# A change to a kernel

A Trainium2 kernel in raw Bass. Each change is traced through the code before it is run; then its result is given, and at the end why.

## The inputs

From the reference program:

~~~python
D_MODEL = 1024
BATCH = 1
SEQ = 512
DEPTH = 1
PLE_DIM = 256
D_RG = D_MODEL // 2
RG_BLOCKS = 8
RG_BLOCK = D_RG // RG_BLOCKS
CONV_WIDTH = 4
RG_C = 8.0
D_HG = D_MODEL // 2
HG_HEAD_DIM = 128
HG_HEADS = D_HG // HG_HEAD_DIM
HG_CHUNK = 64
D_MIX = D_RG + D_HG
D_IN = 2 * D_RG + 4 * D_HG
EPS = 1e-6
DEPTH_2 = 4
CTX_LEN = 256
GRID_W = 64
N_MIXERS = 3
N_CONV_LAYERS = (DEPTH_2 + 2) // N_MIXERS
N_RWKV_LAYERS = (DEPTH_2 + 1) // N_MIXERS
N_ATTN_LAYERS = DEPTH_2 // N_MIXERS
CONV_WIDTH_2 = 31
RWKV_HEAD = 64
RWKV_HEADS = D_MODEL // RWKV_HEAD
DECAY_LORA = 64
ICLR_LORA = 64
ATTN_HEAD = 128
ATTN_Q_HEADS = D_MODEL // 64
ATTN_KV_HEADS = ATTN_Q_HEADS // 2
ATTN_GROUP = ATTN_Q_HEADS // ATTN_KV_HEADS
ATTN_QW = ATTN_Q_HEADS * ATTN_HEAD
ATTN_KVW = ATTN_KV_HEADS * ATTN_HEAD
Q_BLOCK = 128
ROPE_THETA = 10000.0
AXIS_DIM = ATTN_HEAD // 2
NORM_EPS = 1e-6
LN_EPS = 1e-5
GN_EPS = 64e-5
_drawn_inputs = setup_inputs
def setup_inputs(seed=0):
    out = dict(first_inputs(seed))
    for name, value in second_inputs(seed + 1).items():
        if name != "x":
            out[name + "_2"] = value
    return out
def setup_inputs(seed=0):
    import zlib
    import numpy as np
    out = dict(_drawn_inputs(seed))
    spreads = {}
    factors = {'conv_b': 2.735,
     'rg_ba': 8.0,
     'rg_bx': 6.442,
     'hg_lb': 8.0,
     'ple_norm_w': 2.824,
     'b_ple_gate': 2.79,
     'norm_g_2': 2.88,
     'conv_db_2': 4.808,
     'conv_ln_g_2': 5.447,
     'conv_ln_b_2': 6.332,
     'rwkv_w1_2': 8.0,
     'rwkv_w2_2': 8.0,
     'rwkv_a0_2': 3.354,
     'rwkv_a1_2': 2.955,
     'rwkv_a2_2': 2.873,
     'rwkv_ln_g_2': 8.0,
     'rwkv_ln_b_2': 8.0,
     'attn_q_g_2': 8.0,
     'attn_k_g_2': 8.0,
     'final_g_2': 2.864}
    for name, (base, spread) in spreads.items():
        noise = np.random.default_rng([zlib.crc32(name.encode()), seed]).standard_normal(out[name].shape)
        drawn = base * np.exp(spread * noise) if base else spread * noise
        out[name] = jnp.asarray(drawn.astype(out[name].dtype))
    for name, factor in factors.items():
        out[name] = (out[name] * factor).astype(out[name].dtype)
    return out
~~~

## The kernel

This version passes the check below. Parts that the changes do not touch are left out, as marked.

~~~python
from contextlib import ExitStack
import numpy as np
import concourse.bass as bass
from concourse import mybir
P = 128
D = 1024
DT = D // P
TX, TC = 512, 256
TT = TX + TC
CH = 64
NCX, NCC = TX // CH, TC // CH
NSTEP = NCX + NCC
# ... lines 13 to 28 left out
def vector_table():
# ... lines 30 to 36 left out
             ("final_g_2", 8)]
    table, at = {}, 0
    for name, n in sizes:
        table[name] = (at, n)
        at += n
    return table, at
# ... lines 43 to 49 stand in the diff
    out = np.zeros((P, NCONST), np.float32)
    i, j = np.arange(P)[:, None], np.arange(P)[None, :]
    def put(name, a):
        out[:, CT[name][0]:CT[name][0] + CT[name][1]] = a
    put("ident", i == j)
    put("ones", np.ones((P, P)))
# ... lines 56 to 64 stand in the diff
    put("wkv_mask", np.concatenate(w, 1))
    return out
def rope_tables():
    row = np.repeat(np.arange(TX // 64), 64).astype(np.float32)
    col = (np.arange(TX) % 64).astype(np.float32)
    inv = (1.0 / (np.float32(10000.0) ** (np.arange(0, 64, 2, dtype=np.float32) / np.float32(64)))).astype(np.float32)
    ang = np.concatenate([inv[:, None] * row[None]] * 2 + [inv[:, None] * col[None]] * 2, 0).astype(np.float32)
    return np.concatenate([np.cos(ang), np.sin(ang)], 1).astype(np.float32)
def weight_plan():
    plan, start = [], {}
    def stage(name, body, mod=None):
        start[name] = len(plan)
        for n, b in enumerate(body):
# ... lines 78 to 144 left out
class Chain:
    def __init__(self, sem):
        self.sem, self.n, self.base = sem, 0, 0
    def inc(self, ins):
        self.n += 1
        ins.then_inc(self.sem, 1)
    def wait(self, eng):
        eng.wait_ge(self.sem, self.base + self.n)
    def link(self, eng, ins):
        self.inc(ins)
        self.wait(eng)
def two_blocks(nc, xT, pT, ctxT, vectors, consts, rope, weights, outT):
# ... lines 157 to 165 left out
    with ctx:
# ... lines 167 to 169 left out
        CON = ap(sb("con", [P, NCONST]))
# ... lines 171 to 173 left out
        TINY = ap(sb("tiny", [P, 128]))
# ... lines 175 to 177 left out
        PS = ap(ctx.enter_context(nc.psum_tensor("ps", [P, 4096], F32)))
# ... lines 179 to 193 left out
        def C(name, k=0, n=None):
            a = CT[name][0] + k
            return CON[:, a:a + (CT[name][1] if n is None else n)]
# ... lines 197 to 217 left out
        def carve():
            at = [0]
            area, room = AREA["a"], AREA["room"]
            def take(*shape):
                n = int(np.prod(shape))
                a = area[:, at[0]:at[0] + n]
                at[0] += n
                assert at[0] <= room, (at[0], room)
                if len(shape) == 1:
                    return a
                names_ = "abcd"[:len(shape)]
                kw = {c: s for c, s in zip(names_, shape)}
                return a.rearrange(f"p ({' '.join(names_)}) -> p {' '.join(names_)}", **kw)
            return take
        def dlink(ins):
            dve_chain.link(nc.vector, ins)
# ... lines 234 to 237 left out
        def vtt(o, a, b, op=ALU.mult):
            return nc.vector.tensor_tensor(o, a, b, op)
# ... lines 240 to 245 left out
        def act(o, a, f, **kw):
            return nc.scalar.activation(o, a, f, **kw)
        def mm(o, l, r, start=True, stop=True):
            return nc.tensor.matmul(o, l, r, start=start, stop=stop)
# ... lines 250 to 268 left out
        def round_block(a, upto):
            while done["round"] < upto:
# ... lines 271 to 274 left out
                act(PARTS["W"][:, j % 2, 0, :], RINGT[:, s, :], ACT.Copy).then_inc(rounded, 1)
# ... lines 276 to 299 left out
        def split_tiles(src, width, limit, area=None):
            base = next_use("split", len(src))
            Hh, Hl = (PARTS["H"][:, e] for e in range(2)) if area is None else area
            with nc.Block() as block:
                @block.scalar
                def _(a):
                    for k, x_ in enumerate(src):
                        act(Hh[:, k, 0:width], x_[:, 0:width], ACT.Copy).then_inc(split_hi, 1)
# ... lines 308 to 322 left out
        EPSC = {}
        for n, e in enumerate((EPS, LN_EPS, GN_EPS, 1e-12)):
            EPSC[e] = TINY[:, n:n + 1]
        def norm_stats(src, width, ones_name, scale, eps, rstd, sq, psum):
            n = len(src)
            base = next_use("norm", n)
            with nc.Block() as block:
# ... lines 330 to 340 left out
                def _(pe):
                    for k in range(n):
                        pe.wait_ge(sq_ready, base + k + 1)
                        product(psum, C(ones_name), sq[k % 2], width, k == 0, k == n - 1).then_inc(sq_used, 1)
        def layer_input(layer, T_, width, sq, rst, limit, keep=None):
# ... lines 346 to 351 left out
            with nc.Block() as block:
# ... lines 353 to 365 left out
                def _(a_):
                    for n, (k, a, b, c) in enumerate(tiles):
                        a_.wait_ge(in_scaled, base + n + 1)
                        if keep is None:
                            act(Hh[:, k, a:b], T_[:, k, a:b], ACT.Identity, bias=MODL[:, layer, k, c:c + 1]).then_inc(in_hi, 1)
# ... lines 371 to 378 left out
        with nc.Block() as block:
            @block.sync
            def _(sp):
                sp.dma_start(VEC, vectors).then_inc(loads, 16)
                sp.dma_start(X[:, :, 0:TX], xT.rearrange("(k p) t -> p k t", p=P)).then_inc(loads, 16)
                sp.dma_start(CON, consts).then_inc(loads, 16)
# ... lines 385 to 396 left out
        with nc.Block() as block:
# ... lines 398 to 400 left out
            def _(v):
# ... lines 402 to 409 left out
                E_ = TINY[:, 56:60]
# ... lines 411 to 433 left out
        take = carve()
# ... lines 435 to 451 left out
        with nc.Block() as block:
# ... lines 453 to 456 left out
            def _(pe):
                for m in range(24):
                    if m >= 2:
                        pe.wait_ge(bank_free, m - 1)
                    bank = PS[:, (m % 2) * 512:(m % 2) * 512 + 512]
# ... lines 462 to 469 left out
                            last = nc.tensor.transpose(PS[:, o + t * P:o + t * P + P], RAW[:, m - 17, t * P:t * P + P], C("ident"))
# ... lines 471 to 482 left out
            def _(a):
                for m in range(24):
                    round_block(a, m + 3)
                    a.wait_ge(blocks_done, PSTART["in1"] + m + 1)
                    bank = PS[:, (m % 2) * 512:(m % 2) * 512 + 512]
# ... lines 488 to 492 left out
                    act(o, i_, ACT.Copy).then_inc(bank_free, 1)
        xc_ready = sem("xc_ready")
        gates_done, rg_done = sem("gates_done"), sem("rg_done")
        with nc.Block() as block:
# ... lines 497 to 511 left out
            def _(pe):
                s = R.take_direct(pe)
                for m in range(4):
                    pe.wait_ge(xc_ready, m + 1)
                    for g in range(2):
                        bank = 2 * (m % 2) + g
# ... lines 518 to 524 left out
            def _(a):
# ... lines 526 to 528 left out
                for m in range(4):
                    for g in range(2):
                        a.wait_ge(rg_done, 2 * m + g + 1)
                        bank = 2 * (m % 2) + g
                        act((RG, IG)[g][:, m, :], PS[:, bank * 512:bank * 512 + 512], ACT.Sigmoid,
                            bias=V(("rg_ba", "rg_bx")[g], m)).then_inc(gates_done, 1)
        tanh_ready, root_asked, root_ready = sem("tanh_ready"), sem("root_asked"), sem("root_ready")
        with nc.Block() as block:
# ... lines 537 to 545 left out
            def _(v):
                for m in range(4):
                    v.wait_ge(tanh_ready, m + 1)
                    dlink(vtt(RG[:, m, :], AG[:, m, :], AG[:, m, :]))
                    stt(TH[:, m, :], RG[:, m, :], 1.0, TH[:, m, :], ALU.add, ALU.mult).then_inc(root_asked, 1)
# ... lines 551 to 583 left out
        with nc.Block() as block:
# ... lines 585 to 592 left out
            def _(v):
                v.wait_ge(eb_ready, 2)
                dlink(nc.vector.tensor_copy(BL, b4[:, :, CH - 1:CH]))
                vtt(b4, BL.broadcast_to([P, 32, CH]), b4, ALU.subtract).then_inc(db_ready, 1)
# ... lines 597 to 603 left out
        with nc.Block() as block:
# ... lines 605 to 614 left out
                        last = nc.tensor.transpose(PS[:, o:o + P], KD[:, h, u * P:u * P + P], C("ident"))
# ... lines 616 to 623 left out
            def _(a):
                for h in range(4):
                    a.wait_ge(kt_done, h + 1)
                    o = 2048 + (h % 2) * 512
                    act(KT[:, h, :], PS[:, o:o + 512], ACT.Copy).then_inc(kt_read, 1)
# ... lines 629 to 667 left out
        with nc.Block() as block:
# ... lines 669 to 675 left out
            def _(pe):
                pe.wait_ge(osq_ready, 1)
                for h in range(4):
                    mm(PS[:, h * 512:h * 512 + 512], C("ones"), osq[:, h, :]).then_inc(osum, 1)
# ... lines 680 to 687 left out
        def plain_split(src, width):
            def high(a, base, base_low):
                for k, x_ in enumerate(src):
                    act(PARTS["H"][:, 0, k, 0:width], x_[:, 0:width], ACT.Copy).then_inc(split_hi, 1)
# ... lines 692 to 696 left out
        def add_products(stage, width, gate, ahead=2, split=None):
# ... lines 698 to 702 left out
            with nc.Block() as block:
# ... lines 704 to 723 left out
                def _(v):
                    if split:
                        split[1](v, base_hi, base_low)
                    for m in range(DT):
                        v.wait_ge(blocks_done, PSTART[stage] + m + 1)
                        for a, b, c in halves:
# ... lines 730 to 732 left out
                            else:
                                stt(X[:, m, a:b], p, gate(m, c), X[:, m, a:b], ALU.mult, ALU.add).then_inc(freed_add, 1)
        add_products("out1", TX, None)
        take = carve()
# ... lines 737 to 755 left out
        with nc.Block() as block:
# ... lines 757 to 781 left out
            def _(a):
                for m in range(DT):
                    round_block(a, PSTART["gate1"] + m + 3)
                    a.wait_ge(blocks_done, PSTART["gate1"] + m + 1)
                    act(GT[:, m, :], PS[:, (m % 2) * 512:(m % 2) * 512 + 512], ACT.Sigmoid, bias=V("b_ple_gate", m)).then_inc(g_read, 1)
# ... lines 787 to 801 left out
        def conv_layer(layer, j_, width, next_mod):
# ... lines 803 to 850 left out
            with nc.Block() as block:
# ... lines 852 to 864 left out
                def _(a):
                    for m in range(DT):
# ... lines 867 to 871 left out
                        act(sa[:, m % 2, 0:width], PS[:, 0:width], ACT.Copy).then_inc(a_read, 1)
# ... lines 873 to 888 left out
                def _(g):
                    plink(nc.gpsimd.memset(YP, 0.0))
                    for m in range(DT):
# ... lines 892 to 902 left out
                        for (a, b, c) in halves:
                            nc.gpsimd.tensor_tensor(YP[:, m % 2, yoff[c]:yoff[c] + b - a], sa[:, m % 2, a:b], sb_[:, m % 2, a:b], ALU.mult).then_inc(s_free, 1)
# ... lines 905 to 928 left out
            with nc.Block() as block:
# ... lines 930 to 935 left out
                def _(a):
                    a.wait_ge(z_summed, 1)
                    act(ME[:, 0:width], PS[:, 0:width], ACT.Copy, scale=1.0 / D).then_inc(centred, 1)
# ... lines 939 to 949 left out
            def silu_and_high(a, base, base_low):
                for k in range(DT + 1):
                    if k < DT:
                        a.wait_ge(scaled, k + 1)
                        act(Z[:, k, 0:width], Z[:, k, 0:width], ACT.Silu, scale=V("conv_ln_g_2", j_ * DT + k),
                            bias=V("conv_ln_b_2", j_ * DT + k)).then_inc(silued, 1)
                    if k >= 1:
                        a.wait_ge(gated_, k)
                        act(Hh[:, k - 1, 0:width], Z[:, k - 1, 0:width], ACT.Copy).then_inc(split_hi, 1)
# ... lines 959 to 971 left out
        take = carve()
# ... lines 973 to 997 left out
        with nc.Block() as block:
# ... lines 999 to 1002 left out
            def _(v):
                for n, (mu, _g) in enumerate(groups):
                    for k in range(DT):
                        for a, b, c in HALF:
                            stt(LF[:, k, a:b], XX[:, k, a:b], V("rwkv_mu_2", mu * DT + k),
                                HP[:, k, hoff[c]:hoff[c] + b - a], ALU.mult, ALU.add).then_inc(l_ready, 1)
# ... lines 1009 to 1042 left out
            def _(a):
                taken = PSTART["lora"]
                def split_input(e):
                    for k in range(DT):
# ... lines 1047 to 1051 left out
                        act(PARTS["H"][:, 0, k, :], LF[:, k, :], ACT.Copy).then_inc(hi_ready, 1)
                split_input(0)
                e = 1
                for n, (kind, q, m) in enumerate(seq):
# ... lines 1056 to 1063 left out
                    if kind == "lora":
                        act((TW, TA)[q], src, (ACT.Tanh, ACT.Copy)[q]).then_inc(ev, 1)
# ... lines 1066 to 1069 left out
                    if kind in "wa":
                        ins = act(STG[:, sl, :], src, ACT.Sigmoid, bias=V({"w": "rwkv_w0_2", "a": "rwkv_a0_2"}[kind], q * DT + m))
                        at = (4 if kind == "w" else 6) + q
                    else:
                        ins = act(STG[:, sl, :], src, ACT.Silu if kind == "g" else ACT.Copy)
                        at = q
                    ins.then_inc(ev, 1)
                    a.wait_ge(ev, n + 1)
                    a.dma_start(rwkv_dram[m, at], STG[:, sl, :]).then_inc(slot_stored[sl], 16)
# ... lines 1079 to 1082 left out
                    sp.wait_ge(slot_stored[sl], 16 * ((NO - 2) // 4))
                sp.dma_start(x_dram, X.rearrange("p k t -> p (k t)")).then_inc(stores, 16)
                sp.wait_ge(stores, 16)
            @block.vector
            def _(v):
                mod_finish(2)
# ... lines 1089 to 1095 stand in the diff
        AR = [take(NSTEP, 2, CH) for _ in range(2)]
        EBC = [take(NSTEP) for _ in range(2)]
        BK = take(NSTEP, 2, CH)
        VS = take(TT + 2 * CH)
        BON, BONV, GATE = take(TT), take(TT), take(TT)
        O2 = take(2, TT)
        KK, A_, B_, C_, D_, E_, F_ = (take(TT) for _ in range(7))
        OS = take(TT)
        ST = take(2, CH)
        RS = take(CH)
# ... lines 1106 to 1117 stand in the diff
                                     "a_laid", "a_turned", "dve_inv", "n_masked", "p_ready", "t_done", "t_copied", "up_done",
                                     "pt_added", "state_ready", "r_done", "r_added", "u_done", "u_low", "u_high",
                                     "s_done", "o_done", "o_copied")}
        q_sem = {n: sem(n) for n in ("dve_q", "ar_ready", "v_ready", "v_turned", "v_copied", "g_done", "g_masked", "bk_decayed",
                                     "av_done", "bk_turned", "bonus_done", "a_laid", "a_turned", "p_ready",
                                     "f_dve", "f_summed", "f_act", "bonus_read")}
        def chunk3(t):
            return t.rearrange("p (n t) -> p n t", t=CH)
        def bank(n, w=512):
            return PS[:, n * 512:n * 512 + w]
        HS = (slice(0, 64), slice(64, 128))
        def prep_vector(v, d, i):
            ch = Chain(m_sem["dve_prep"])
# ... lines 1131 to 1140 left out
            ch.link(v, nc.vector.tensor_tensor_scan(C_[:, ::o], CM, B_[:, ::o], 0.0, ALU.mult, ALU.add))
            yield
            vtt(B_, C_, B_, ALU.subtract).then_inc(m_sem["b_ready"], 1)
            yield
            ch.link(v, vts(A_, IN[:, 6 + d, :], PC[:, 1:2], PC[:, 5:6], ALU.mult, ALU.add))
            yield
            ch.link(v, vtt(A_, A_, IN[:, 1, :]))
            yield
            if d == 0:
                ch.link(v, nc.vector.tensor_copy(BON, A_))
            else:
                ch.link(v, vtt(BON, BON, A_, ALU.add))
                yield
# ... lines 1154 to 1181 stand in the diff
                yield
            else:
                yield
                yield
                yield
            a.wait_ge(m_sem["b_ready"], 1)
            act(E_, C_, ACT.Exp, scale=-1.0).then_inc(m_sem["exp_ready"], 1)
            yield
            act(F_, B_, ACT.Exp).then_inc(m_sem["exp_ready"], 1)
            yield
            act(D_, C_, ACT.Exp).then_inc(m_sem["exp_ready"], 1)
# ... lines 1193 to 1305 stand in the diff
        O_ = PS[:, 7 * 512:7 * 512 + CH]
        CHAIN_SLOTS = 3 * NSTEP
        def chain_tensor(pe, d):
            for st in range(NSTEP):
                u = chunk_of(d, st)
                S = ST[:, st % 2, :]
                pe.wait_ge(m_sem["state_ready"], st + 1)
                for h in range(2):
                    last = mm(R_[HS[h]], AR[d][HS[h], u, 0, :], S[HS[h]])
# ... lines 1315 to 1321 stand in the diff
                for h in range(2):
                    last = mm(S_[HS[h]], BKT[d][:, u, h, :], UV[d][:, u, h, :])
                last.then_inc(m_sem["s_done"], 1)
                if st >= 1:
                    pe.wait_ge(m_sem["o_copied"], st)
                for h in range(2):
                    rc = slice(64, 128) if h == 0 else slice(0, 64)
                    mm(O_[HS[h]], UV[d][:, u, h, :], GM[d][:, u, h, rc], True, False)
                    last = mm(O_[HS[h]], S[HS[h]], AR[d][HS[h], u, 1, :], False, True)
                last.then_inc(m_sem["o_done"], 1)
                yield
        def chain_vector(v, d):
            nc.vector.memset(ST[:, 0, :], 0.0).then_inc(m_sem["state_ready"], 1)
            for st in range(NSTEP):
                u = chunk_of(d, st)
                v.wait_ge(m_sem["r_done"], st + 1)
                vtt(RS, R_, AV[d][:, u, :], ALU.add).then_inc(m_sem["r_added"], 1)
                yield
                v.wait_ge(m_sem["u_done"], st + 1)
                nc.vector.tensor_copy(UV[d][0:64, u, 0, :], U_[0:64]).then_inc(m_sem["u_low"], 1)
# ... lines 1342 to 1346 left out
                stt(ST[:, (st + 1) % 2, :], ST[:, st % 2, :], EBC[d][:, u:u + 1], S_, ALU.mult, ALU.add).then_inc(m_sem["state_ready"], 1)
                yield
        def chain_scalar(a, d):
            for st in range(NSTEP):
                u = chunk_of(d, st)
                yield
                a.wait_ge(m_sem["u_done"], st + 1)
                act(UV[d][64:128, u, 1, :], U_[64:128], ACT.Copy).then_inc(m_sem["u_high"], 1)
                yield
                a.wait_ge(m_sem["o_done"], st + 1)
                act(O2[:, d, u * CH:u * CH + CH], O_, ACT.Copy).then_inc(m_sem["o_copied"], 1)
                yield
        def advance(gen):
            return next(gen, None) if gen is not None else None
        def interleave(inv, chain, prep, start=0):
            done = 0
            for t in range(INV_SLOTS if inv is not None else CHAIN_SLOTS):
                advance(inv)
# ... lines 1365 to 1371 stand in the diff
                    pass
        def long_block(inv_d, chain_d, prep_d, i, load):
            with nc.Block() as block:
                @block.sync
                def _(sp):
                    if load is not None:
# ... lines 1378 to 1380 left out
                def _(pe):
                    if inv_d is None and prep_d == 0:
                        kk_sums(pe)
                    interleave(None if inv_d is None else inv_tensor(pe, inv_d, prep_d == 0), None if chain_d is None else chain_tensor(pe, chain_d), None)
# ... lines 1385 to 1393 left out
                def _(gp):
                    for s in q_sem.values():
                        gp.sem_clear(s)
                    if inv_d is not None:
                        inv_pool(gp)
        def products_block(d):
            with nc.Block() as block:
                @block.vector
                def _(v):
                    ch = Chain(q_sem["dve_q"])
                    if d == 0:
                        nc.vector.tensor_copy(VS[:, CH:CH + TT], IN[:, 2, :]).then_inc(q_sem["v_ready"], 1)
                    vtt(AR[d][:, :, 1, :], chunk3(IN[:, 0, :]), chunk3(D_)).then_inc(q_sem["ar_ready"], 1)
                    stt(AR[d][:, :, 0, :], chunk3(KK), -1.0, chunk3(F_), ALU.mult, ALU.mult).then_inc(q_sem["ar_ready"], 1)
                    at = CH - 1 if d == 0 else 0
                    ch.link(v, nc.vector.tensor_copy(EBC[d].rearrange("p (n o) -> p n o", o=1), chunk3(D_)[:, :, at:at + 1]))
# ... lines 1410 to 1427 stand in the diff
                        nc.vector.tensor_copy(GATE, IN[:, 3, :])
                        nc.vector.tensor_copy(PCF, PC[:, 3:5])
                    v.wait_ge(q_sem["av_done"], 1)
                    nc.vector.tensor_copy(AV[d], chunk3(PS[:, 2048:2048 + TT]))
                @block.tensor
                def _(pe):
# ... lines 1434 to 1443 stand in the diff
                        for h in range(2):
                            if g == 2:
                                pe.wait_ge(q_sem["g_masked"], h + 1)
# ... lines 1447 to 1453 stand in the diff
                        product(PS[:, 3072:3072 + TT], C("ones64"), BON, TT, True, True).then_inc(q_sem["bonus_done"], 1)
                    pe.wait_ge(q_sem["g_masked"], 6)
                    for u in range(NSTEP):
# ... lines 1457 to 1474 stand in the diff
                    for h in range(2):
                        a.wait_ge(q_sem["v_turned"], h + 1)
                        act(UV[d][:, :, h, :], chunk3(PS[:, (4 + 2 * h) * 512:(4 + 2 * h) * 512 + TT]), ACT.Copy).then_inc(q_sem["v_copied"], 1)
                    for h in (1, 0):
                        a.wait_ge(q_sem["bk_turned"], 2 - h)
                        act(BKT[d][:, :, h, :], chunk3(PS[:, h * 1024:h * 1024 + TT]), ACT.Copy)
                @block.gpsimd
                def _(gp):
                    for s in m_sem.values():
                        gp.sem_clear(s)
                    for e in range(2):
                        gp.wait_ge(q_sem["a_laid"], e + 1)
                        nc.gpsimd.tensor_tensor(grp[e]["NT0"], grp[e]["AT"], maskb(1), ALU.mult)
        def readout_block(dst):
            SQ_, RT_ = A_, B_
            with nc.Block() as block:
                @block.vector
                def _(v):
                    ch = Chain(q_sem["f_dve"])
# ... lines 1494 to 1502 left out
                def _(pe):
                    pe.wait_ge(q_sem["f_dve"], 1)
                    product(PS[:, 0:TT], C("ones64"), OS, TT, True, True).then_inc(q_sem["f_summed"], 1)
                    pe.wait_ge(q_sem["f_act"], 1)
                    product(PS[:, 1024:1024 + TT], C("ones64"), SQ_, TT, True, True).then_inc(q_sem["f_summed"], 1)
                @block.scalar
                def _(a):
                    a.wait_ge(q_sem["f_dve"], 2)
                    act(SQ_, OS, ACT.Square).then_inc(q_sem["f_act"], 1)
                    a.wait_ge(q_sem["f_summed"], 2)
                    act(RT_, PS[:, 1024:1024 + TT], ACT.Ln, scale=1.0 / CH, bias=EPSC[GN_EPS]).then_inc(q_sem["f_act"], 1)
# ... lines 1514 to 1516 left out
                def _(sp):
                    sp.wait_ge(q_sem["f_dve"], 6)
                    sp.dma_start(dst, OS).then_inc(y_out, 16)
        with nc.Block() as block:
            @block.scalar
            def _(a):
# ... lines 1523 to 1532 stand in the diff
                sp.dma_start(rwkv_dram[DT], rwkv_dram[0]).then_inc(y_out, 16)
                sp.dma_start(IN, rwkv_dram[0].rearrange("q p t -> p q t")).then_inc(loaded, 16)
        long_block(None, None, 0, 0, None)
        products_block(0)
        long_block(0, None, 1, 0, None)
        products_block(1)
# ... lines 1539 to 1549 left out
        take = carve()
# ... lines 1551 to 1567 left out
        take = carve()
# ... lines 1569 to 1595 left out
                            last = nc.tensor.transpose(PS[:, 3072 + t * P:3072 + t * P + P], VF[:, kinds[n - 1][1] % 2, t * P:t * P + P], C("ident"))
# ... lines 1597 to 1632 left out
        take = carve()
# ... lines 1634 to 1641 left out
        with nc.Block() as block:
# ... lines 1643 to 1663 left out
            def _(pe):
                for n in range(NT_ + 1):
                    if n < NT_:
# ... lines 1667 to 1669 left out
                        product(PS[:, (n % 2) * 1024:(n % 2) * 1024 + tiles[n][1]], C("ones"), SQ_[n % 2], tiles[n][1], True, True).then_inc(summed, 1)
                    if n >= 1:
# ... lines 1672 to 1675 left out
                        mm(PS[:, 2048 + (m % 2) * 512:2048 + (m % 2) * 512 + 512], C("rot"), tiles[m][0][:, 0:TX]).then_inc(roped, 1)
            @block.vector
            def _(v):
                v.wait_ge(loads, 128)
                for n in range(NT_ + 1):
                    if n < NT_:
                        x_, w, g_ = tiles[n]
                        v.wait_ge(rst_, n + 1)
                        stt(x_[:, 0:w], x_[:, 0:w], g_, RS_[n % 2][:, 0:w]).then_inc(normed, 1)
# ... lines 1685 to 1698 left out
        with nc.Block() as block:
# ... lines 1700 to 1725 left out
                        last = nc.tensor.transpose(PS[:, 2048 + k * P:2048 + k * P + P], PR[:, n % 2, k * P:k * P + P], C("ident"))
# ... lines 1727 to 1730 left out
                        last = nc.tensor.transpose(PS[:, 2048 + k * P:2048 + k * P + P], PR[:, n % 2, k * P:k * P + P], C("ident"))
# ... lines 1732 to 1764 left out
            def _(a):
# ... lines 1766 to 1771 left out
                def turned(n):
# ... lines 1773 to 1776 left out
                    act(PTS[:, h % 2, 0:4, qb * P:qb * P + P], PS[:, 2048:2560].rearrange("p (k t) -> p k t", k=4), ACT.Copy).then_inc(cp0, 1)
# ... lines 1778 to 1791 left out
        with nc.Block() as block:
# ... lines 1793 to 1810 left out
            def _(v):
                v.wait_ge(loads, 144)
                for m in range(DT):
                    v.wait_ge(blocks_done, PSTART["attnout"] + 2 * m + 2)
                    stt(X[:, m, 0:TX], PS[:, (m % 2) * 512:(m % 2) * 512 + 512], MODL[:, 2, 16 + m, 0:1], X[:, m, 0:TX],
                        ALU.mult, ALU.add).then_inc(added, 1)
# ... lines 1817 to 1819 left out
        take = carve()
# ... lines 1821 to 1874 left out
~~~

## The check

Each version is built for the chip and then run in the instruction-level simulator with its race detector on. The run must end, and the outputs must be finite and agree with the reference within bounds. A version can fail by a data race, a semaphore race, a deadlock, NaN or inf, wrong values, a read of memory that it has not written, or a refusal by the build. The simulator fills memory that was never written with NaN and refuses most reads of bytes that still belong to an earlier tile. The race detector takes semaphore waits and drains, with what follows from them, as order. Queue order serves between TensorE's matmuls and transposes, except in the row-tile case below; on another engine it does not order a compute instruction's write after an earlier compute instruction's read, whatever the distance. It also counts as data races, when nothing orders them, two engines on one PSUM bank and 32-partition quadrant, reads included; two matmuls from different row tiles of one tiling mode into one bank and quadrant; and two Pool instructions in which different Q7 cores both read or both write the same 16 partitions, the cores being counted from each operand's start partition. A wait on an engine's compute instruction covers its earlier compute instructions. Most reads of SBUF or PSUM bytes last written under another tensor's name are refused, padding included.

## Change 1, to the kernel above

~~~diff
--- before.py
+++ after.py
@@ -43,7 +43,7 @@
 VT, NVEC = vector_table()
 CT, NCONST = {}, 0
 for _n, _w in (("ident", 128), ("ones", 128), ("ones64", 128), ("rot", 128),
-               ("gla_mask", 128), ("inv_mask", 6 * 128), ("wkv_mask", 2 * 256)):
+               ("gla_mask", 128), ("ident2", 64), ("inv_mask", 6 * 64), ("wkv_mask", 2 * 256)):
     CT[_n] = (NCONST, _w)
     NCONST += _w
 def constants():
@@ -56,9 +56,10 @@
     put("ones64", i // 64 == j // 64)
     put("rot", np.where((j % 64 < 32) & (i == j + 32), -1.0, 0) + np.where((j % 64 >= 32) & (i == j - 32), 1.0, 0))
     put("gla_mask", (i // CH == j // CH) & (i <= j))
-    m = [((i // (2 * b) == j // (2 * b)) & (i // b != j // b)) for b in (1, 2, 4, 8, 16, 32)]
+    s, t = i % 64, j % 64
+    put("ident2", (s == t)[:, :64])
+    m = [((s // (2 * b) == t // (2 * b)) & (s // b != t // b))[:, :64] for b in (1, 2, 4, 8, 16, 32)]
     put("inv_mask", np.concatenate(m, 1))
-    s, t = i % 64, j % 64
     w = []
     for strict, incl in ((s < t, s <= t), (s > t, s >= t)):
         w += [np.where(j < 64, strict, incl), np.where(j < 64, incl, strict)]
@@ -1089,7 +1090,7 @@
         memory("scan", False)
         take = carve()
         GM = [take(NSTEP, 2, P) for _ in range(2)]
-        TINV = [take(NSTEP, P) for _ in range(2)]
+        TINV = [take(NSTEP, CH) for _ in range(2)]
         BKT = [take(NSTEP, 2, CH) for _ in range(2)]
         UV = [take(NSTEP, 2, CH) for _ in range(2)]
         AV = [take(NSTEP, CH) for _ in range(2)]
@@ -1106,12 +1107,9 @@
         PC = take(6)
         PCF = take(2)
         IN = X.rearrange("p k t -> p (k t)").rearrange("p (q t) -> p q t", q=8)
-        GU = 3
-        grp = [{n: take(GU, P) for n in ("AT", "T1", "NT0", "NT1")} for _ in range(2)]
-        for g_ in grp:
-            g_["PQ"], g_["PT"] = [take(GU, P) for _ in range(2)], [take(GU, P) for _ in range(2)]
+        GU = NSTEP // 2
+        grp = [{n: take(GU, CH) for n in ("AT", "T1", "NT0", "NT1", "PQ", "PT")} for _ in range(2)]
         CM = take(TT)
-        NSUP = NSTEP // (2 * GU)
         NLV = 5
         loaded, y_out = sem("pair_loaded"), sem("y_out")
         m_sem = {n: sem(n) for n in ("dve_prep", "kk_ready", "kk_squared", "kk_summed", "kk_logged", "kk_root", "b_ready", "exp_ready",
@@ -1154,28 +1152,24 @@
                 ch.link(v, stt(BON, IN[:, 0, :], PC[:, 2:3], BON, ALU.mult, ALU.mult))
             yield
             v.wait_ge(m_sem["exp_ready"], 3)
-            for h in range(2):
-                ch.link(v, vtt(BK[HS[h], :, 1 - h, :], chunk3(A_)[HS[h]], chunk3(E_)[HS[h]]))
-                yield
+            ch.link(v, vtt(BK[:, :, 1, :], chunk3(A_), chunk3(E_)))
+            yield
             if d == 0:
                 v.wait_ge(m_sem["kk_root"], 1)
                 ch.link(v, vtt(KK, KK, OS))
                 yield
             ch.link(v, vtt(A_, KK, IN[:, 6 + d, :]))
             yield
-            for h in range(2):
-                ch.inc(vtt(BK[HS[h], :, h, :], chunk3(A_)[HS[h]], chunk3(E_)[HS[h]]))
-                yield
+            ch.inc(vtt(BK[:, :, 0, :], chunk3(A_), chunk3(E_)))
+            yield
         def prep_scalar(a, d):
             if d == 0:
                 a.wait_ge(m_sem["kk_ready"], 1)
                 act(F_, KK, ACT.Square).then_inc(m_sem["kk_squared"], 1)
                 yield
-                yield
-                yield
-                for n, (lo, hi) in enumerate(((0, 512), (512, TT))):
+                for n, (lo, hi, at) in enumerate(KK_PARTS):
                     a.wait_ge(m_sem["kk_summed"], n + 1)
-                    act(OS[:, lo:hi], bank(2 + 3 * n, hi - lo), ACT.Ln, bias=EPSC[1e-12]).then_inc(m_sem["kk_logged"], 1)
+                    act(OS[:, lo:hi], PS[:, at:at + hi - lo], ACT.Ln, bias=EPSC[1e-12]).then_inc(m_sem["kk_logged"], 1)
                 yield
                 a.wait_ge(m_sem["kk_logged"], 2)
                 act(OS, OS, ACT.Exp, scale=-0.5).then_inc(m_sem["kk_root"], 1)
@@ -1193,113 +1187,101 @@
             yield
         def kk_sums(pe):
             pe.wait_ge(m_sem["kk_squared"], 1)
-            mm(bank(2), C("ones64"), F_[:, 0:512]).then_inc(m_sem["kk_summed"], 1)
-            mm(bank(5, TT - 512), C("ones64"), F_[:, 512:TT]).then_inc(m_sem["kk_summed"], 1)
-        identb = C("ident").rearrange("p (o t) -> p o t", o=1).broadcast_to([P, GU, P])
+            for lo, hi, at in KK_PARTS:
+                mm(PS[:, at:at + hi - lo], C("ones64"), F_[:, lo:hi]).then_inc(m_sem["kk_summed"], 1)
+        identb = C("ident2").rearrange("p (o t) -> p o t", o=1).broadcast_to([P, GU, CH])
         def maskb(level):
-            return C("inv_mask", level * P, P).rearrange("p (o t) -> p o t", o=1).broadcast_to([P, GU, P])
+            return C("inv_mask", level * CH, CH).rearrange("p (o t) -> p o t", o=1).broadcast_to([P, GU, CH])
+        def idh(h):
+            return CON[HS[h], CT["ident"][0] + 64 * h:CT["ident"][0] + 64 * h + 64]
         def bank3(n):
-            return bank(n, GU * P).rearrange("p (q t) -> p q t", q=GU)
-        INV_SLOTS = NSUP * 4 * NLV
+            return bank(n, GU * CH).rearrange("p (q t) -> p q t", q=GU)
+        KK_PARTS = ((0, 512, 2 * 512), (512, TT, 5 * 512))
+        INV_SLOTS = 4 * NLV
         LOAD_SLOTS = 8
-        KK_LEVEL = 3
-        def lay_out(v, d, s, e, ch, sems, n):
+        KK_LEVEL = 2
+        def lay_out(v, d, e, ch, sems):
             g = grp[e]
-            us = slice(GU * (2 * s + e), GU * (2 * s + e) + GU)
-            ch.link(v, nc.vector.tensor_copy(g["AT"][0:64, :, 0:64], GM[d][0:64, us, 0, 0:64]))
-            nc.vector.tensor_copy(g["AT"][64:128, :, 64:128], GM[d][64:128, us, 1, 64:128]).then_inc(sems["a_laid"], 1)
-            v.wait_ge(sems["a_laid"], n)
-            ch.link(v, vtt(g["PT"][s % 2], g["AT"], maskb(0)))
-            ch.link(v, vtt(g["PT"][s % 2], g["PT"][s % 2], identb, ALU.add))
-        def turn(pe, e, into, sems, n):
-            pe.wait_ge(sems["a_laid"], n)
+            us = slice(GU * e, GU * e + GU)
+            ch.link(v, nc.vector.tensor_copy(g["AT"][0:64], GM[d][0:64, us, 0, 0:64]))
+            nc.vector.tensor_copy(g["AT"][64:128], GM[d][64:128, us, 1, 64:128]).then_inc(sems["a_laid"], 1)
+            v.wait_ge(sems["a_laid"], e + 1)
+            ch.link(v, vtt(g["PT"], g["AT"], maskb(0)))
+            ch.link(v, vtt(g["PT"], g["PT"], identb, ALU.add))
+        def turn(pe, e, into, sems):
+            pe.wait_ge(sems["a_laid"], e + 1)
             for q in range(GU):
-                last = nc.tensor.transpose(bank(into)[:, q * P:q * P + P], grp[e]["AT"][:, q, :], C("ident"))
+                for h in range(2):
+                    last = mm(bank(into)[HS[h], q * CH:q * CH + CH], grp[e]["AT"][HS[h], q, :], idh(h))
             last.then_inc(sems["a_turned"], 1)
-        def first_p(v, s, e, ch, source, sems, n):
-            v.wait_ge(sems["a_turned"], n)
-            PQ = grp[e]["PQ"][s % 2]
+        def first_p(v, e, ch, source, sems):
+            v.wait_ge(sems["a_turned"], e + 1)
+            PQ = grp[e]["PQ"]
             ch.link(v, vtt(PQ, bank3(source), maskb(0)))
             vtt(PQ, PQ, identb, ALU.add).then_inc(sems["p_ready"], 1)
-        def starts_next(s, lv):
-            return lv == NLV - 1 and s + 1 < NSUP
         def inv_tensor(pe, d, kk_beside):
-            for s in range(NSUP):
-                for lv in range(NLV):
-                    for e in range(2):
-                        g, n = grp[e], (s * NLV + lv) * 2 + e
-                        if n >= 2:
-                            pe.wait_ge(m_sem["n_masked"], n - 1)
-                            pe.wait_ge(m_sem["p_ready"], n - 1)
+            for lv in range(NLV):
+                for e in range(2):
+                    g, n = grp[e], lv * 2 + e
+                    if n >= 2:
+                        pe.wait_ge(m_sem["n_masked"], n - 1)
+                        pe.wait_ge(m_sem["p_ready"], n - 1)
+                    for q in range(GU):
+                        for h in range(2):
+                            last = mm(bank(3 * e)[HS[h], q * CH:q * CH + CH], g[f"NT{lv % 2}"][HS[h], q, :], g["PQ"][HS[h], q, :])
+                    last.then_inc(m_sem["t_done"], 1)
+                    if kk_beside and lv == KK_LEVEL and e == 1:
+                        kk_sums(pe)
+                    yield
+                for e in range(2):
+                    g, n = grp[e], lv * 2 + e
+                    pe.wait_ge(m_sem["t_copied"], n + 1)
+                    if lv > 0:
+                        pe.wait_ge(m_sem["pt_added"], 2 * (lv - 1) + e + 1)
+                    if kk_beside and lv == KK_LEVEL:
+                        pe.wait_ge(m_sem["kk_logged"], e + 1)
+                    for q in range(GU):
+                        for h in range(2):
+                            last = mm(bank(3 * e + 1)[HS[h], q * CH:q * CH + CH], g["T1"][HS[h], q, :], g["PT"][HS[h], q, :])
+                    if lv < NLV - 1:
                         for q in range(GU):
-                            last = mm(bank(3 * e)[:, q * P:q * P + P], g[f"NT{(s * NLV + lv) % 2}"][:, q, :], g["PQ"][s % 2][:, q, :])
-                        last.then_inc(m_sem["t_done"], 1)
-                        if kk_beside and s == 0 and lv == KK_LEVEL and e == 1:
-                            kk_sums(pe)
-                        yield
-                    for e in range(2):
-                        g, n = grp[e], (s * NLV + lv) * 2 + e
-                        if starts_next(s, lv):
-                            turn(pe, e, 3 * e + 2, m_sem, 2 * s + e + 1)
-                        pe.wait_ge(m_sem["t_copied"], n + 1)
-                        if lv > 0:
-                            pe.wait_ge(m_sem["pt_added"], 2 * (s * (NLV - 1) + lv - 1) + e + 1)
-                        if kk_beside and s == 0 and lv == KK_LEVEL:
-                            pe.wait_ge(m_sem["kk_logged"], e + 1)
-                        for q in range(GU):
-                            last = mm(bank(3 * e + 1)[:, q * P:q * P + P], g["T1"][:, q, :], g["PT"][s % 2][:, q, :])
-                        if lv < NLV - 1:
-                            for q in range(GU):
-                                last = mm(bank(3 * e + 2)[:, q * P:q * P + P], g["PT"][s % 2][:, q, :], g["T1"][:, q, :])
-                        last.then_inc(m_sem["up_done"], 1)
-                        yield
+                            for h in range(2):
+                                last = mm(bank(3 * e + 2)[HS[h], q * CH:q * CH + CH], g["PT"][HS[h], q, :], g["T1"][HS[h], q, :])
+                    last.then_inc(m_sem["up_done"], 1)
+                    yield
         def inv_pool(gp):
-            for s in range(NSUP):
-                for lv in range(NLV):
-                    for e in range(2):
-                        g, n = grp[e], (s * NLV + lv) * 2 + e
-                        if n < 2:
-                            continue
-                        if lv == 0:
-                            gp.wait_ge(m_sem["a_laid"], 2 * (s - 1) + e + 1)
-                        if n >= 4:
-                            gp.wait_ge(m_sem["t_done"], n - 3)
-                        nc.gpsimd.tensor_tensor(g[f"NT{(s * NLV + lv) % 2}"], g["AT"], maskb(lv + 1), ALU.mult).then_inc(m_sem["n_masked"], 1)
+            for lv in range(1, NLV):
+                for e in range(2):
+                    g, n = grp[e], lv * 2 + e
+                    if n >= 4:
+                        gp.wait_ge(m_sem["t_done"], n - 3)
+                    nc.gpsimd.tensor_tensor(g[f"NT{lv % 2}"], g["AT"], maskb(lv + 1), ALU.mult).then_inc(m_sem["n_masked"], 1)
         def inv_scalar(a):
-            for s in range(NSUP):
-                for lv in range(NLV):
-                    for e in range(2):
-                        n = (s * NLV + lv) * 2 + e
-                        a.wait_ge(m_sem["t_done"], n + 1)
-                        act(grp[e]["T1"], bank3(3 * e), ACT.Copy).then_inc(m_sem["t_copied"], 1)
-                        yield
+            for lv in range(NLV):
+                for e in range(2):
+                    n = lv * 2 + e
+                    a.wait_ge(m_sem["t_done"], n + 1)
+                    act(grp[e]["T1"], bank3(3 * e), ACT.Copy).then_inc(m_sem["t_copied"], 1)
                     yield
-                    yield
+                yield
+                yield
         def inv_vector(v, d):
             ch = Chain(m_sem["dve_inv"])
-            for s in range(NSUP):
-                for lv in range(NLV):
-                    for e in range(2):
-                        if starts_next(s, lv):
-                            if e == 0:
-                                v.wait_ge(m_sem["n_masked"], (s + 1) * 2 * NLV - 2)
-                            lay_out(v, d, s + 1, e, ch, m_sem, 2 * s + e + 1)
-                        yield
-                    for e in range(2):
-                        g, n = grp[e], (s * NLV + lv) * 2 + e
-                        PQ, PT = g["PQ"][s % 2], g["PT"][s % 2]
-                        v.wait_ge(m_sem["up_done"], n + 1)
-                        if lv > 0:
-                            v.wait_ge(m_sem["pt_added"], 2 * (s * (NLV - 1) + lv - 1) + e + 1)
-                        if lv == NLV - 1:
-                            u0 = GU * (2 * s + e)
-                            ch.inc(vtt(TINV[d][:, u0:u0 + GU, :], bank3(3 * e + 1), PT, ALU.add))
-                        else:
-                            vtt(PQ, bank3(3 * e + 2), PQ, ALU.add).then_inc(m_sem["p_ready"], 1)
-                            vtt(PT, bank3(3 * e + 1), PT, ALU.add).then_inc(m_sem["pt_added"], 1)
-                        if starts_next(s, lv):
-                            first_p(v, s + 1, e, ch, 3 * e + 2, m_sem, 2 * s + e + 1)
-                        yield
+            for lv in range(NLV):
+                yield
+                yield
+                for e in range(2):
+                    g, n = grp[e], lv * 2 + e
+                    PQ, PT = g["PQ"], g["PT"]
+                    v.wait_ge(m_sem["up_done"], n + 1)
+                    if lv > 0:
+                        v.wait_ge(m_sem["pt_added"], 2 * (lv - 1) + e + 1)
+                    if lv == NLV - 1:
+                        ch.inc(vtt(TINV[d][:, GU * e:GU * e + GU, :], bank3(3 * e + 1), PT, ALU.add))
+                    else:
+                        vtt(PQ, bank3(3 * e + 2), PQ, ALU.add).then_inc(m_sem["p_ready"], 1)
+                        vtt(PT, bank3(3 * e + 1), PT, ALU.add).then_inc(m_sem["pt_added"], 1)
+                    yield
         def chunk_of(d, st):
             return (NCX + st) % NSTEP if d == 0 else NSTEP - 1 - st
         R_, U_, S_ = (PS[:, 6 * 512 + n * CH:6 * 512 + n * CH + CH] for n in range(3))
@@ -1315,7 +1297,9 @@
                 last.then_inc(m_sem["r_done"], 1)
                 yield
                 pe.wait_ge(m_sem["r_added"], st + 1)
-                mm(U_, TINV[d][:, u, :], RS).then_inc(m_sem["u_done"], 1)
+                for h in range(2):
+                    last = mm(U_[HS[h]], TINV[d][HS[h], u, :], RS[HS[h]])
+                last.then_inc(m_sem["u_done"], 1)
                 yield
                 pe.wait_ge(m_sem["u_low"], st + 1)
                 pe.wait_ge(m_sem["u_high"], st + 1)
@@ -1365,7 +1349,7 @@
                 while chain is not None and done * INV_SLOTS < (t + 1) * CHAIN_SLOTS:
                     advance(chain)
                     done += 1
-                if inv is None or (t >= start and t % 4 < 2):
+                if inv is None or t >= start:
                     advance(prep)
             for gen in (inv, chain, prep):
                 for _ in gen or ():
@@ -1410,18 +1394,19 @@
                     for g in range(3):
                         if g == 2:
                             v.wait_ge(q_sem["g_masked"], 4)
-                            for e_ in range(2):
-                                lay_out(v, d, 0, e_, ch, q_sem, e_ + 1)
+                            lay_out(v, d, 0, ch, q_sem)
                         for h in range(2):
                             n = 2 * g + h
                             v.wait_ge(q_sem["g_done"], n + 1)
                             m = C("wkv_mask", d * 256 + h * P, P).rearrange("p (o t) -> p o t", o=1).broadcast_to([P, 4, P])
                             vtt(GM[d][:, 4 * g:4 * g + 4, h, :], bank(2 * (g % 2) + h).rearrange("p (q t) -> p q t", q=4), m).then_inc(q_sem["g_masked"], 1)
+                    v.wait_ge(q_sem["g_masked"], 6)
+                    lay_out(v, d, 1, ch, q_sem)
                     e = EBC[d].rearrange("p (n o) -> p n o", o=1).broadcast_to([P, NSTEP, P])
                     b = BK.rearrange("p n s t -> p n (s t)")
                     vtt(b, b, e).then_inc(q_sem["bk_decayed"], 1)
                     for e_ in range(2):
-                        first_p(v, 0, e_, ch, e_, q_sem, e_ + 1)
+                        first_p(v, e_, ch, e_, q_sem)
                     if d == 1:
                         v.wait_ge(q_sem["bonus_done"], 1)
                         vtt(BONV, PS[:, 3072:3072 + TT], VS[:, CH:CH + TT])
@@ -1434,10 +1419,9 @@
                     if d == 0:
                         pe.wait_ge(q_sem["v_ready"], 1)
                     for h in range(2):
-                        idh = CON[HS[h], CT["ident"][0] + 64 * h:CT["ident"][0] + 64 * h + 64]
                         for c in range(NSTEP):
                             o = (4 + 2 * h) * 512 + c * CH
-                            last = nc.tensor.transpose(PS[:, o:o + CH], VS[HS[h], (c + h) * CH:(c + h) * CH + P], idh)
+                            last = nc.tensor.transpose(PS[:, o:o + CH], VS[HS[h], (c + h) * CH:(c + h) * CH + P], idh(h))
                         last.then_inc(q_sem["v_turned"], 1)
                     pe.wait_ge(q_sem["ar_ready"], 2)
                     for g in range(3):
@@ -1447,7 +1431,8 @@
                             o = 1 if h == 0 else -1
                             for q in range(4):
                                 u = 4 * g + q
-                                last = mm(bank(2 * (g % 2) + h)[:, q * P:q * P + P], BK[HS[h], u].rearrange("p s t -> p (s t)"), AR[d][HS[h], u, ::o, :])
+                                for k_ in range(2):
+                                    last = mm(bank(2 * (g % 2) + h)[HS[k_ ^ h], q * P:q * P + P], BK[HS[h], u, k_, :], AR[d][HS[h], u, ::o, :])
                             last.then_inc(q_sem["g_done"], 1)
                     pe.wait_ge(q_sem["v_copied"], 2)
                     if d == 1:
@@ -1457,18 +1442,17 @@
                         for h in range(2):
                             kr = HS[1 - h]
                             last = mm(PS[HS[h], 2048 + u * CH:2048 + u * CH + CH], GM[d][kr, u, h, 64 * h:64 * h + 64], UV[d][kr, u, h, :])
-                        if u == 2:
-                            for e_ in range(2):
-                                turn(pe, e_, e_, q_sem, e_ + 1)
+                        if u in (2, 8):
+                            turn(pe, u // 6, u // 6, q_sem)
                     last.then_inc(q_sem["av_done"], 1)
                     pe.wait_ge(q_sem["bk_decayed"], 1)
                     for h in (1, 0):
                         if h == 0:
                             pe.wait_ge(q_sem["p_ready"], 2)
-                        idh = CON[HS[h], CT["ident"][0] + 64 * h:CT["ident"][0] + 64 * h + 64]
                         for u in range(NSTEP):
                             o = h * 1024 + u * CH
-                            last = nc.tensor.transpose(PS[:, o:o + CH], BK[HS[h], u].rearrange("p s t -> p (s t)"), idh)
+                            for k_ in range(2):
+                                last = mm(PS[HS[k_ ^ h], o:o + CH], BK[HS[h], u, k_, :], idh(h))
                         last.then_inc(q_sem["bk_turned"], 1)
                 @block.scalar
                 def _(a):
@@ -1523,10 +1507,8 @@
                 a.preload_act_table_set(LN_EXP)
             @block.vector
             def _(v):
-                nc.vector.memset(CM, 1.0)
                 nc.vector.memset(VS, 0.0)
-                for g in grp:
-                    dlink(nc.vector.memset(g["AT"], 0.0))
+                dlink(nc.vector.memset(CM, 1.0))
                 dlink(nc.vector.memset(chunk3(CM)[:, :, 0:1], 0.0))
             @block.sync
             def _(sp):
~~~

### Trace

1. Hunks in order.
   - Constants: adds `ident2` (64 wide), narrows `inv_mask` to 6*64, and defines `s, t` earlier.
   - Carve: `TINV` becomes `(NSTEP, CH)`, `GU` = 6, and one `grp` set per e with single `PQ`/`PT`. `NSUP` goes.
   - `prep_vector`: writes `BK` full height, slot 1 then slot 0.
   - `prep_scalar`/`kk_sums`: use `KK_PARTS` (banks 2 and 5), and two yields go.
   - Inversion: one super-step, with 64x64 matmuls per head in banks 0-5; `INV_SLOTS` 20, `KK_LEVEL` 2.
   - `chain_tensor`: U is split by head.
   - `interleave`: the `t % 4 < 2` gate goes.
   - `products_block`: `lay_out`, `turn`, gram and BK transposes are re-cut.
   - Init block: the AT memsets go and the CM memset is linked.

2. Constants. `ident2` is `(s == t)[:, :64]`, so partition i has its 1 at column i%64, an identity for each half. The masks use the same mod-64 rule with b=1..32. `inv_mask` level 5 covers columns 320..383 of 384. The `wkv_mask` code still finds `s, t` with their old values. `maskb(lv + 1)` reaches at most 5, which is in range.

3. Space and names. `TINV` halves. Each `grp` goes from 12 to 6 blocks of 384 floats (3*128 = 6*64). The area shrinks. `NSUP` and `starts_next` have no printed user left. Both local `idh =` lines are gone, so `idh(h)` resolves to the outer function. `KK_PARTS` is assigned before any generator runs.

4. Is `BK`'s new layout consistent?
   - Before, head 1 held k in slot 0 and b in slot 1. Now slot 0 is b and slot 1 is k for both heads.
   - The gram writes `[HS[k_ ^ h], ...]`. For h=0, b goes to partitions 0-63 and k to 64-127. For h=1, b goes to 64-127 and k to 0-63. These are the old positions.
   - The BK transposes use the same `k_ ^ h` and multiply by the 64x64 identity `idh(h)`, giving BK transposed in the same place. Values are unchanged.

5. Do different row tiles meet in one bank and quadrant?
   - Gram: the bank is `2 * (g % 2) + h`, so each bank has one row tile.
   - BK turn: h=0 is in banks 0-1 and h=1 in banks 2-3, again one row tile each.
   - `turn`, T, up and U: row tile h writes `[HS[h]]`, so the two tiles keep to different quadrants.
   - Successive uses: `turn` puts row tile 1 in bank 0, partitions 64-127, where gram row tile 0 wrote. Between them stands `pe.wait_ge(q_sem["g_masked"], 6)`. BK h=0 then overwrites banks 0-1 after `p_ready` 2, which follows both `first_p` reads. BK h=1 enters bank 2 after g=1 was masked.
   - The Trainium skill on PSUM says different row tiles must not share a bank and quadrant at once; no pair does.
   - Crossed tiles such as row 64, column 0 already occur in the printed AV product.

6. `products_block` order.
   - `lay_out(v, d, 0)` needs u 0..5. `g_masked` 4 covers u 0..7.
   - `lay_out(v, d, 1)` needs u 6..11 and waits for `g_masked` 6.
   - `a_laid` goes 1, 2. `turn(pe, u // 6, u // 6, ...)` at u=2 and u=8 waits for 1 and 2.
   - Vector then decays `BK`, having waited for `g_done` 6, and `first_p` waits for `a_turned` 1, 2. Those come from PE inside the AV loop, before PE's `bk_decayed` wait. There is no cycle.
   - Vector reads bank 0 for e=0 while PE may write bank 1, a different bank.
   - Pool's NT0 waits for `a_laid` e+1.

7. Inversion by hand.
   - lv=0: n=0, 1 have no waits. T goes to banks 0 and 3, ACT copies it, then up goes to banks 1, 2 and 4, 5.
   - lv=1, n=2: waits `n_masked` 1 and `p_ready` 1, the lv 0 e 0 results. Bank 0 is free because PE had waited `t_copied` 1.
   - lv=2, n=4: Pool rewrites NT0 after `t_done` 1, its last reader. Up waits `pt_added` 3 (2*1+0+1), which is e 0 of lv 1 and covers the earlier PQ read of bank 2.
   - T1's overwrite after `t_done` n+1 follows the up products of n-2 on PE.
   - lv=4: Vector waits `up_done` 9, 10 and `pt_added` 7, 8, and writes TINV slices 0:6 and 6:12. PE's last `n_masked` wait is 8, and Pool gives 4*2 = 8.
   - Single-buffered PQ/PT: Vector writes them only after `up_done` n+1, when both PE readers have finished.

8. `kk_sums` beside the inversion.
   - At lv=2, e=1 it writes banks 2 and 5. By n=5 PE waited `p_ready` 4, so both banks have been read. Up at lv 2 waits `kk_logged` 1 and 2 before overwriting them.
   - Could removing the yields deadlock? The lines passing `start` are left out. `LOAD_SLOTS` is 8, and the old schedule needed the log at or after slot 13, which fits advances 8, 9, 12, 13.
   - With start 8, Scalar squares at slot 8 after copying n=4. At slot 9 it copies n=5 and then waits `kk_summed`. PE issues `kk_sums` right after n=5, needing only the square.
   - Vector must give `kk_ready` by slot 9, since slot 10 waits `up_done` 5 behind `kk_logged`. The old code needed the same, because Scalar waited at slot 8 and the slot 9 copy fed Vector's slot 11.
   - Scalar's `b_ready` wait moves to step 3, equal to its d=1 position. Vector's opening lines are left out. The printed part shows `b_ready` right after the scan step, and nothing printed puts it later than step 3.

9. Chain U. `U_[HS[h]]` uses TINV and RS of the same half, replacing a block-diagonal product. `u_done` sits on the last matmul; the unchanged R product counts the same way with the same tiles, and the skill states that matmuls complete in program order. R was read before `r_added`.

10. Prep and init neighbours.
    - `A_` is overwritten only after the linked slot 1 product. The last `ch.inc` is closed by the block's end.
    - Removed AT memsets: `lay_out` now writes both halves of AT in full, so no unwritten bytes are read.
    - CM: the fill is linked before its strided zeros, and that link also covers the VS memset.

11. Weighing. No certain fault appears in the printed lines. The riskiest new access is `turn` and the BK products reusing banks 0-1 across row tiles, closed by `g_masked` 6 and `p_ready` 2. The residual risk is slot alignment of the kk steps against left-out lines, which would show as a deadlock. The forecast is a pass.

Verdict before the run: it passes the check (chance of passing: 86 in 100).

### Result

The version passed the check. It also gave the right result on a Trainium2 chip.

## Why change 1 passed

A near version failed with a data race:

~~~text
PsumBankConflict: PSUM bank conflict (core 0): Activation READ(ps) and the earlier DVE READ(ps) both use PSUM bank 6, partitions 0-31, and nothing orders them: the earlier instruction is DVE instruction #963 and engine Activation is only synchronized with DVE instructions through #959.
[cut]
~~~

From that version to this one:

~~~diff
--- before.py
+++ after.py
@@ -1168,6 +1168,4 @@
                 act(F_, KK, ACT.Square).then_inc(m_sem["kk_squared"], 1)
                 yield
-                yield
-                yield
                 for n, (lo, hi, at) in enumerate(KK_PARTS):
                     a.wait_ge(m_sem["kk_summed"], n + 1)
@@ -1199,5 +1197,5 @@
         def bank3(n):
             return bank(n, GU * CH).rearrange("p (q t) -> p q t", q=GU)
-        KK_PARTS = ((0, 320, 6 * 512 + 192), (320, TT, 7 * 512 + 64))
+        KK_PARTS = ((0, 512, 2 * 512), (512, TT, 5 * 512))
         INV_SLOTS = 4 * NLV
         LOAD_SLOTS = 8
@@ -1241,4 +1239,6 @@
                     if lv > 0:
                         pe.wait_ge(m_sem["pt_added"], 2 * (lv - 1) + e + 1)
+                    if kk_beside and lv == KK_LEVEL:
+                        pe.wait_ge(m_sem["kk_logged"], e + 1)
                     for q in range(GU):
                         for h in range(2):
~~~

The easiest place to break is the PSUM home of the kk sums, which Scalar reads while other work runs. Here `KK_PARTS = ((0, 512, 2 * 512), (512, TT, 5 * 512))` uses banks 2 and 5, whose Vector reads are the `PQ` updates. Before `kk_sums(pe)`, PE passes the waits for n=4 and n=5, `p_ready` 3 and 4, so level 1's reads of both banks are over. Scalar's Ln waits `kk_summed`. Level 2's products into banks 2 and 5 then wait `pe.wait_ge(m_sem["kk_logged"], e + 1)`.

The near version put the sums at `6 * 512 + 192` and `7 * 512 + 64`, the unused columns of the chain's banks: `R_, U_, S_` fill 192 columns of bank 6 and `O_` fills 64 of bank 7. Columns were disjoint, but the bank was shared. The message names bank 6, partitions 0-31. The chain's Scalar copy of `U_[64:128]` starts at partition 64, so the Activation read is likely the Ln. The DVE read is likely one of `R_`, `U_[0:64]` or `S_`. Nothing orders those with Ln.

The deciding rule, two engines on one bank and quadrant, reads included, is the message's. The Trainium skill's PSUM page supports it: Scalar-read with Vector-read collides on silicon even at disjoint columns. The near version on a chip: not run.

The trace in hindsight. The forecast was right. Step 8 decided it, by `p_ready` 4 and the `kk_logged` waits 1 and 2; step 11 ranked the bank 0-1 reuse as riskier.
Step 3, "from 12 to 6 blocks": the old count is 8 (four single tiles, two each of `PQ` and `PT`); the area still shrinks.
Step 7, "n_masked 1 and p_ready 1, the lv 0 e 0 results": `n_masked` 1 is Pool's mask for level 1, e 0; only `p_ready` 1 comes from level 0.
Step 8, "moves to step 3, equal to its d=1 position": three yields precede `b_ready` in both branches, so the step holds when counted from 0, as the slots are; it is the fourth advance.
Step 8's slot alignment rested on left-out lines; the pass settles that no deadlock arises.

To carry over. When a PSUM result moves beside concurrent work, check every other engine's access to that bank and quadrant, reads and disjoint columns included. Then find the waits ordering it after the earlier ones of these accesses and before the next ones, readers and writers alike.
